# A change to a kernel

A Trainium2 kernel in raw Bass. Each change is traced through the code before it is run; then its result is given, and at the end why.

## The inputs

From the reference program:

~~~python
D_MODEL = 1024
BATCH = 1
SEQ = 256
DEPTH = 2
CHUNK = 64
D_MIX = D_MODEL
D_A = 3 * D_MIX // 8
A_BLOCK_DIM = 64
A_BLOCKS = D_A // A_BLOCK_DIM
CONV_WIDTH = 4
RG_C = 8.0
B_HEAD_DIM = 64
D_B = 3 * D_MIX // 8
B_HEADS = D_B // B_HEAD_DIM
Q_BLOCK = 128
D_C = D_MIX - D_A - D_B
C_GROUP = 16
C_GROUPS = D_C // C_GROUP
C_STATE = 64
N_IN = 2 * D_A + 3 * D_B + B_HEADS + D_C
D_FF = 2816
ALPHA = (2 * DEPTH) ** 0.25
BETA = (8 * DEPTH) ** -0.25
LN_EPS = 1e-5
RMS_EPS = 1e-6
kernel_name = "hybrid_rglru_fox_s5_macaron_deepnorm"
~~~

The reference program's inputs, by name, type and shape:

~~~text
x: float32 [1, 256, 1024]
ffn1_w_gate: float32 [2, 1024, 2816]
ffn1_w_up: float32 [2, 1024, 2816]
ffn1_w_down: float32 [2, 2816, 1024]
ln1_g: float32 [2, 1024]
ln1_b: float32 [2, 1024]
w_in: float32 [2, 1024, 2182]
conv_w: float32 [2, 4, 384]
conv_b: float32 [2, 384]
rg_w_a: float32 [2, 6, 64, 64]
rg_b_a: float32 [2, 384]
rg_w_x: float32 [2, 6, 64, 64]
rg_b_x: float32 [2, 384]
rg_lambda: float32 [2, 384]
fox_b_f: float32 [2, 6]
s5_a_re: float32 [2, 16, 64]
s5_a_im: float32 [2, 16, 64]
s5_log_dt: float32 [2, 16]
s5_b_re: float32 [2, 16, 64, 16]
s5_b_im: float32 [2, 16, 64, 16]
s5_c_re: float32 [2, 16, 16, 64]
s5_c_im: float32 [2, 16, 16, 64]
s5_d: float32 [2, 256]
s5_w_glu: float32 [2, 256, 256]
mix_norm_g: float32 [2, 1024]
w_out: float32 [2, 1024, 1024]
ln2_g: float32 [2, 1024]
ln2_b: float32 [2, 1024]
ffn2_w_gate: float32 [2, 1024, 2816]
ffn2_w_up: float32 [2, 1024, 2816]
ffn2_w_down: float32 [2, 2816, 1024]
ln3_g: float32 [2, 1024]
ln3_b: float32 [2, 1024]
~~~

## The kernel

This version passes the check below. Parts that the changes do not touch are left out, as marked.

~~~python
from contextlib import ExitStack
from collections import namedtuple
import math
import concourse.bass as bass
from concourse import mybir
ALU = mybir.AluOpType
ACT = mybir.ActivationFunctionType
F32 = mybir.dt.float32
F32R = mybir.dt.float32r
I32 = mybir.dt.int32
P = 128
DEPTH, SEQ, DM, DFF = 2, 256, 1024, 2816
# ... lines 13 to 17 left out
CGROUP, CSTATE = 16, 64
S5_TILES = (DC // CGROUP) * CSTATE // P
BLK = 4
NBLK = SEQ // BLK
CH = 2 * CGROUP
# ... lines 23 to 74 left out
def trunk(nc, x, w, out):
    ctx = ExitStack()
    with ctx:
# ... lines 78 to 88 left out
        xT_f = sb("xT_f", [P, 2, 4, P])
        xtok = sb("xtok", [P, TT, DM])
        xn = sb("xn", [P, TT, DM])
        lngb = sb("lngb", [P, 2, DM])
        act_hi = sb("act_hi", [P, ACT_TILES, SEQ], F32R)
        act_lo = sb("act_lo", [P, ACT_TILES, SEQ], F32R)
        bn = sb("bn", [P, TT, 2, 6])
        mv = sb("mv", [P, TT, 2])
        std = sb("std", [P, TT])
        rstd = sb("rstd", [P, TT])
        ident = sb("ident", [P, P])
        mask = sb("mask", [P, SEQ])
        tri = sb("tri", [P, SEQ])
        ones = sb("ones", [P, 2])
        eps = sb("eps", [P, 2])
        gidx = sb("gidx", [P, 1], I32)
        gbit = sb("gbit", [P, 1], I32)
        oddg = sb("oddg", [P, 2])
        parR = sb("parR", [P, P])
        par = sb("par", [P, P])
        dtrow = sb("dtrow", [P, 2])
        ct = sb("ct", [P, S5_TILES, NBLK])
        st = sb("st", [P, S5_TILES, NBLK])
        dec = sb("dec", [P, S5_TILES, NBLK])
        u4 = sb("u4", [P, S5_TILES, NBLK + 1])
        cpow = sb("cpow", [P, 2, S5_TILES, BLK + 1, CH])
        kst = sb("kst", [P, S5_TILES, BLK * CH])
        dd = sb("dd", [P, S5_TILES])
        pq = sb("pq", [P, 26, 8])
        rg = sb("rg", [P, 16, 3])
        wrg = sb("wrg", [P, 2, 3, P])
        wglu = sb("wglu", [P, 2, DC])
        bf = sb("bf", [P, HEADS])
        ax = sb("ax", [P, 3, SEQ + 3])
        qT = sb("qT", [P, 3, SEQ])
        kpad = sb("kpad", [P, HEADS, SEQ])
        mixbuf = sb("mixbuf", [P, 9, SEQ])
        uT = sb("uT", [P, 2, SEQ])
        xa, xa_r = shared("xa", "xa_r", [P, 3, SEQ])
        rgbuf, rgbuf_r = shared("rgbuf", "rgbuf_r", [P, 9, SEQ])
        gin, gin_r = shared("gin", "gin_r", [P, 2, 2 * SEQ])
        gs = sb("gs", [P, 2, SEQ])
        flog = sb("flog", [P, TT, HEADS])
        fx = sb("fx", [P, 8, TT, HEADS])
        logf = sb("logf", [P, TT, HEADS])
        mx = sb("mx", [P, HEADS, 2])
        nmx = sb("nmx", [P, HEADS, 2])
        rsum = sb("rsum", [P, HEADS, 2])
        rrec = sb("rrec", [P, HEADS, 2])
        gstd = sb("gstd", [P, 3, TT])
        grstd = sb("grstd", [P, 3, TT])
        silu = gs[:, :, :].rearrange("p a n -> p (a n)")
        hid = uT[:, :, :].rearrange("p a n -> p (a n)")
        gg, osq = mixbuf[:, 0:3, :], mixbuf[:, 3:6, :]
        vv = mixbuf[:, 6:9, :].rearrange("p a n -> p (a n)").rearrange("p (t n) -> p t n", t=TT)
        ig, av, th = (rgbuf[:, 3 * i:3 * i + 3, :] for i in range(3))
        bpow = mixbuf[:, 0:8, :].rearrange("p a n -> p (a n)").rearrange("p (r i n) -> p r i n", r=2, i=S5_TILES)
        bst = rgbuf[:, 0:8, :].rearrange("p a n -> p (a n)").rearrange("p (r i n) -> p r i n", r=2, i=S5_TILES)
        wp = fx[:, :, :, :].rearrange("p a t n -> p (a t n)")[:, 0:40].rearrange("p (a n) -> p a n", a=5)
        gflat = gin[:, :, :].rearrange("p a n -> p (a n)")
        cexp = gflat[:, 0:512].rearrange("p (a b c n) -> p a b c n", a=2, b=2, c=2)
        bnat = gflat[:, 512:768].rearrange("p (a i n) -> p a i n", a=2, i=8)
        cnat = gflat[:, 768:1024].rearrange("p (a b n) -> p a b n", a=2, b=2)
        dgd = xa[:, 2, :].rearrange("p (i n) -> p i n", i=S5_TILES)
        crow = mixbuf[:, 3, :]
        btmp = xa[:, 0:2, :].rearrange("p a (b c) -> p (a b) c", c=CGROUP).rearrange("p (a b) c -> p a b c", a=4)
        ptmp = xn[:, 0, :].rearrange("p (a i n) -> p a i n", a=4, i=S5_TILES)
        ksb = xn[0:CH, 1, :].rearrange("p (i n) -> p i n", i=S5_TILES)
        s5_t = xn[:, :, :].rearrange("p t n -> p (t n)").rearrange("p (a n) -> p a n", a=4)
# ... lines 158 to 163 stand in the diff
            return qT[:, 2, :] if p == 2 else qf[:, p, :]
        def head_rows(h):
            return slice(64 * (h % 2), 64 * (h % 2) + 64)
        def decay_row(h):
            return 64 * (1 - h % 2)
        def hid_tiles(q):
            if q == PAIRS - 1:
                return xa_r[:, 0:2, :], gin_r[:, 0, :].rearrange("p (a n) -> p a n", a=2)
            o = 2 * (q % 2)
            return act_hi[:, o:o + 2, :], act_lo[:, o:o + 2, :]
        def out_tile(tile):
            if tile == ACT_TILES:
                return rgbuf_r[:, 3, :], rgbuf_r[:, 6, :]
            o = tile if tile < ACT_TILES else tile - ACT_TILES - 1
            return act_hi[:, o, :], act_lo[:, o, :]
        squared = (gs, osq, ig)
        banks = ctx.enter_context(nc.psum_tensor("bank", [P, 8, 512], F32))
        bank = [banks[:, i, :] for i in range(8)]
        def sem(name):
            return ctx.enter_context(nc.semaphore(name))
        x_loaded = [sem(f"x_loaded{t}") for t in range(TT)]
        const_pool = sem("const_pool")
        const_vec = sem("const_vec")
        raw_loaded = [sem(f"raw_loaded{s}") for s in range(RING)]
        hi_done = sem("hi_done")
        lo_done = sem("lo_done")
        pieces_used = sem("pieces_used")
        lngb_loaded = sem("lngb_loaded")
        params_loaded = sem("params_loaded")
        x0_transposed = sem("x0_transposed")
        x_in_hi = sem("x_in_hi")
        x_in_lo = sem("x_in_lo")
        rows_final = sem("rows_final")
        c_turned = sem("c_turned")
        cpow_ready = sem("cpow_ready")
        b_turned = sem("b_turned")
        bst_ready = sem("bst_ready")
        k_summed = sem("k_summed")
        k_evac = sem("k_evac")
        k_diag = sem("k_diag")
        kst_ready = sem("kst_ready")
        u4_ready = sem("u4_ready")
        s_summed = sem("s_summed")
        y_summed = sem("y_summed")
        y_gelu = sem("y_gelu")
        half_loaded = sem("half_loaded")
        half_hi = sem("half_hi")
        half_lo = sem("half_lo")
        out_ready = sem("out_ready")
        stored = sem("stored")
        table_loaded = sem("table_loaded")
        dt_spread = sem("dt_spread")
        par_turned = sem("par_turned")
        par_ready = sem("par_ready")
        ys_gelu = sem("ys_gelu")
        glu_ready = sem("glu_ready")
        glu_sig = sem("glu_sig")
        sqrt_done = sem("sqrt_done")
        gate_gelu = sem("gate_gelu")
        c_ready = sem("c_ready")
        q_ones = sem("q_ones")
        f_evac = sem("f_evac")
        oc_done = sem("oc_done")
        decay_tanh = sem("decay_tanh")
        c_evac = sem("c_evac")
        Layer = namedtuple("Layer", (
            "par_v", "par_a", "tab_step", "tok_ready", "hid_turned", "silu_done", "hid_done", "hid_hi", "hid_lo", "y_ready", "ln_v", "mv_ready", "std_ready", "xn_ready",
            "xT_turned", "xT_affine", "xT_hi_done", "xT_lo_done", "xtok_step", "z_half", "z_evac",
            "conv_first", "conv_step", "gates_ready", "gate_sig", "decay_done",
# ... lines 233 to 250 left out
        def last_rows_read(engine, L, n, t, half):
            if (n, t) == (2, 1):
                engine.wait_ge(x_in_lo, L * 4 + 4 + 2)
            elif n or t:
                engine.wait_ge(of_layer[L].xT_lo_done, 4 * n + 2 * t)
        LN_NAMES = ("ln1", "ln2", "ln3")
# ... lines 257 to 273 left out
        def _(sp):
# ... lines 275 to 280 left out
            def load(n, src, k, width, cols=slice(None)):
                if n >= RING:
                    sp.wait_ge(pieces_used, n - RING + 1)
                sp.dma_start(piece(raw, n, k, width)[:, :, cols], src).then_inc(raw_loaded[slot(n)], 16)
            def small(L):
# ... lines 286 to 288 left out
                todo = [(dtrow[96:104, :], w["s5_log_dt"].rearrange("l (t g) -> l t g", g=2)[L]),
                        (dd[0:CH, :], w["s5_d"].rearrange("l (i p) -> l p i", p=CH)[L])]
                for name, key in rows.items():
                    src = w[key]
                    if name == "conv_w":
                        src = src.rearrange("l k (t n) -> l (k t) n", n=P)
                    elif key in ("s5_a_re", "s5_a_im"):
                        src = src.rearrange("l (r g) s -> l r (g s)", g=2)
                    else:
                        src = src.rearrange("l (r n) -> l r n", n=P)
                    todo.append((parR[ROW[name]:ROW[name] + src.shape[1], :], src[L]))
# ... lines 300 to 310 left out
            def ffn(L, f):
                base = L * LAYER_N
                todo = small(L) if f == 0 else []
                def some_params(n):
                    if todo and L == 0:
                        sp.wait_ge(const_pool, 11)
                    for dst, src in todo[:n]:
                        sp.dma_start(dst, src).then_inc(params_loaded, 16)
# ... lines 319 to 365 left out
        def _(pool):
# ... lines 367 to 391 left out
            for L in range(DEPTH):
# ... lines 393 to 397 left out
                def load_gb(n):
                    for h, k in enumerate("gb"):
                        src = w[f"{LN_NAMES[n]}_{k}"][L]
                        src = src.rearrange("(o n) -> o n", o=1).to_broadcast([P, DM])
                        pool.dma_start(lngb[:, h, :], src).then_inc(lngb_loaded, 16)
# ... lines 403 to 453 left out
                tab(pool.tensor_tensor(btmp[:, 1], bnat[:, 1], ci, ALU.mult), settle=False)
                tab(pool.tensor_tensor(btmp[:, 2], bnat[:, 1], cr, ALU.mult), settle=False)
                tab(pool.tensor_tensor(btmp[:, 3], bnat[:, 0], ci, ALU.mult), settle=False)
                last = slice((BLK - 1) * CH, BLK * CH)
                tab(pool.memset(bpow[:, :, :, last], 0.0))
                for half in range(2):
                    rows = slice(64 * half, 64 * half + 64)
                    cols = slice(last.start + CGROUP * half, last.start + CGROUP * half + CGROUP)
                    tab(pool.tensor_tensor(bpow[rows, 0, :, cols], btmp[rows, 0], btmp[rows, 1], ALU.subtract),
                        settle=False)
                    tab(pool.tensor_tensor(bpow[rows, 1, :, cols], btmp[rows, 2], btmp[rows, 3], ALU.add),
                        settle=half == 1)
                ar, ai = spread(22, CH), spread(23, CH)
                def times_a(re, im, re_out, im_out, sign):
                    tab(pool.tensor_tensor(ptmp[:, 0], re, ar, ALU.mult), settle=False)
                    tab(pool.tensor_tensor(ptmp[:, 1], im, ai, ALU.mult), settle=False)
                    tab(pool.tensor_tensor(ptmp[:, 2], im, ar, ALU.mult), settle=False)
                    tab(pool.tensor_tensor(ptmp[:, 3], re, ai, ALU.mult))
                    tab(pool.tensor_tensor(re_out, ptmp[:, 0], ptmp[:, 1], ALU.subtract if sign > 0 else ALU.add),
                        settle=False)
                    tab(pool.tensor_tensor(im_out, ptmp[:, 2], ptmp[:, 3], ALU.add if sign > 0 else ALU.subtract))
                for b in range(BLK - 1, 0, -1):
                    old, new = slice(b * CH, (b + 1) * CH), slice((b - 1) * CH, b * CH)
                    times_a(bpow[:, 0, :, old], bpow[:, 1, :, old], bpow[:, 0, :, new], bpow[:, 1, :, new], 1)
                assert tabs[0] == TAB_B, tabs
                pool.wait_ge(cpow_ready, 2 * L + 2)
                for b in range(BLK):
                    times_a(cpow[:, 0, :, b, :], cpow[:, 1, :, b, :], cpow[:, 0, :, b + 1, :], cpow[:, 1, :, b + 1, :], -1)
                assert tabs[0] == TAB_CPOW, tabs
                tab(pool.tensor_scalar(dec[:, :, 1:], spread(25, NBLK - 1), 1.0, 1.0, ALU.mult, ALU.mult), settle=False)
                cw, sw = pq[:, 10, :], pq[:, 11, :]
                def double():
                    nonlocal cw, sw
                    tab(pool.tensor_tensor(wp[:, 2, :], cw, cw, ALU.mult), settle=False)
                    tab(pool.tensor_tensor(wp[:, 3, :], sw, sw, ALU.mult), settle=False)
                    tab(pool.tensor_tensor(wp[:, 4, :], cw, sw, ALU.mult))
                    tab(pool.tensor_tensor(wp[:, 0, :], wp[:, 2, :], wp[:, 3, :], ALU.subtract), settle=False)
                    tab(pool.tensor_tensor(wp[:, 1, :], wp[:, 4, :], wp[:, 4, :], ALU.add))
                    cw, sw = wp[:, 0, :], wp[:, 1, :]
                double()
                double()
                n = 1
                while n < NBLK:
                    cb = cw.rearrange("p (a o) -> p a o", o=1).to_broadcast([P, 8, n])
                    sbr = sw.rearrange("p (a o) -> p a o", o=1).to_broadcast([P, 8, n])
                    t0, t1 = ptmp[:, 0, :, 0:n], ptmp[:, 1, :, 0:n]
                    tab(pool.tensor_tensor(ct[:, :, n:2 * n], ct[:, :, 0:n], cb, ALU.mult), settle=False)
                    tab(pool.tensor_tensor(st[:, :, n:2 * n], st[:, :, 0:n], cb, ALU.mult), settle=False)
                    tab(pool.tensor_tensor(t0, st[:, :, 0:n], sbr, ALU.mult), settle=False)
                    tab(pool.tensor_tensor(t1, ct[:, :, 0:n], sbr, ALU.mult))
                    tab(pool.tensor_tensor(ct[:, :, n:2 * n], ct[:, :, n:2 * n], t0, ALU.subtract), settle=False)
                    tab(pool.tensor_tensor(st[:, :, n:2 * n], st[:, :, n:2 * n], t1, ALU.add))
                    double()
                    n *= 2
                assert tabs[0] == TAB_DONE, tabs
                affine(0)
                scale_residual()
                pool.wait_ge(ly.xT_lo_done, 4)
                pool.memset(qf[:, :, :], 1.0).then_inc(q_ones, 1)
                def attn_scale(h):
                    pool.wait_ge(ly.rrec_done, h + 1)
                    pool.tensor_scalar(prob[h % 2][:, 0:P], prob[h % 2][:, 0:P], rrec[:, h, 0:1], 1.0, ALU.mult,
                                       ALU.mult).then_inc(ly.pn_done, 1)
                    pool.tensor_scalar(prob[h % 2][:, P:], prob[h % 2][:, P:], rrec[:, h, 1:2], 1.0, ALU.mult,
                                       ALU.mult).then_inc(ly.pn_done, 1)
                def squares(g, src, n):
                    for t in range(n):
                        if g == 1:
                            pool.wait_ge(ly.rg_v, RG_V_GATED + t)
                        elif g == 2:
# ... lines 524 to 529 stand in the diff
                squares(0, lambda t: uT[:, t, :], 2)
                attn_scale(2)
                attn_scale(3)
                attn_scale(4)
                attn_scale(5)
                squares(1, lambda t: gg[:, t, :], 3)
                squares(2, head_out, 3)
                pool.wait_ge(ly.pv_done, HEADS)
                load_gb(1)
                affine(1)
                scale_residual()
                load_gb(2)
                if L < DEPTH - 1:
                    affine(2)
        @block.scalar
        def _(act):
            A = nc.scalar
            def split_hi(n, cols=slice(None)):
                act.wait_ge(raw_loaded[slot(n)], loaded(n))
                A.activation(piece(whi, n, 8, PC)[:, :, cols], piece(raw, n, 8, PC)[:, :, cols], ACT.Copy).then_inc(hi_done, 1)
            act.wait_ge(const_pool, 11)
            A.activation(std[:, 0:1], eps[:, 0:1], ACT.Silu).then_inc(table_loaded, 1)
            for e in range(4):
                act.wait_ge(x0_transposed, e + 1)
                A.activation(xT_hi[:, 4 * (e % 2):4 * (e % 2) + 4, (e // 2) * P:(e // 2 + 1) * P],
                             bank[X_BANKS[e]][:, :].rearrange("p (a n) -> p a n", a=4), ACT.Copy).then_inc(x_in_hi, 1)
                if e == 1:
                    act.wait_ge(half_loaded, 16)
                    A.activation(whi[:, 0, 0:4 * PC], raw[:, 0, 0:4 * PC], ACT.Copy).then_inc(half_hi, 1)
            act.wait_ge(raw_loaded[0], 16)
            A.activation(whi[:, 0, 4 * PC:], raw[:, 0, 4 * PC:], ACT.Copy).then_inc(hi_done, 1)
            for L in range(DEPTH):
                ly, prev = of_layer[L], of_layer[L - 1] if L else None
                base = L * LAYER_N
                def ahead(n):
                    if n < DEPTH * LAYER_N:
                        split_hi(n)
                def silu_rows(f, t):
                    if t == 0:
                        act.wait_ge(ly.tok_ready, 2 * f + 1)
                    else:
                        act.wait_ge(pieces_used, used(L, gate_pos(f, 0)))
                    cols = slice(t * PC, (t + 1) * PC)
                    A.activation(silu[:, cols], bank[TOK_BANKS[t][0]][:, 0:PC], ACT.Silu).then_inc(ly.silu_done, 1)
                def silu_pair(f, q):
                    act.wait_ge(pieces_used, used(L, gate_pos(f, q)))
                    A.activation(silu, bank[4][:, :], ACT.Silu).then_inc(ly.silu_done, 1)
                def hidden_hi(f, q):
                    if q == 0:
                        act.wait_ge(ly.hid_turned, f + 1)
                        src = bank[7][:, :]
                    else:
                        act.wait_ge(ly.hid_done, silu_count(f, q))
                        src = hid
                    if 2 <= q < PAIRS - 1:
                        act.wait_ge(pieces_used, used(L, down_pos(f, q - 2)))
                    A.activation(hid_tiles(q)[0], src.rearrange("p (a n) -> p a n", a=2), ACT.Copy)\
                        .then_inc(ly.hid_hi, 1)
                def ffn(f):
                    silu_rows(f, 0)
                    ahead(base + gate_pos(f, 1))
                    silu_rows(f, 1)
                    ahead(base + up_pos(f, 1))
                    ahead(base + down_pos(f, 0))
                    hidden_hi(f, 0)
                    for q in range(1, PAIRS - 2):
                        if q == 2 and f == 0:
                            exponentials()
                            outputs_in()
                        silu_pair(f, q)
# ... lines 600 to 638 left out
                def responses_in():
                    for n in range(2):
                        act.wait_ge(k_summed, 2 * L + n + 1)
                        A.activation(ksb[:, 4 * n:4 * n + 4, :], bank[5 + 2 * n][0:CH, :], ACT.Copy).then_inc(k_evac, 1)
                def responses():
                    act.wait_ge(k_diag, L + 1)
                    for b in range(BLK):
                        A.activation(kst[b * CH:(b + 1) * CH, :, b * CH:], ksb[:, :, 0:(BLK - b) * CH], ACT.Copy)\
# ... lines 647 to 683 left out
                def ahead_mix(m):
                    split_hi(base + MIX_BASE + m + LEAD)
# ... lines 686 to 690 left out
                def evac(e, dst, fn=ACT.Copy, **kw):
                    z_wait(e)
                    A.activation(dst, bank[z_bank(e)][:, 0:SEQ], fn, **kw).then_inc(ly.z_evac, 1)
                def blocks_in():
                    z_wait(5)
                    src = bank[z_bank(4)].rearrange("p (q j s) -> p q j s", q=2, s=BLK)
                    for i in range(4):
                        for b in range(BLK):
                            A.activation(u4[b * CH:(b + 1) * CH, i::4, 1:], src[i * CH:(i + 1) * CH, :, :, b], ACT.Copy)\
                                .then_inc(u4_ready, 1)
                def s5_gelu():
                    act.wait_ge(y_summed, L + 1)
                    A.activation(gin[:, 0, :], bank[2][:, :], ACT.Gelu_apprx_tanh).then_inc(y_gelu, 1)
# ... lines 704 to 719 left out
                    A.activation(flog[:, t, :], bank[2 * t + 1][:, DB - PC:VT_W], ACT.Copy).then_inc(f_evac, 1)
                    A.activation(vv[:, t, PC:], bank[2 * t + 1][:, 0:DB - PC], ACT.Copy).then_inc(ly.z_evac, 1)
                def conv_tap(f):
                    act.wait_ge(ly.z_evac, 5 + f)
                    A.activation(xa[:, f, :], ax[:, f, 0:SEQ], ACT.Identity, bias=prow("conv_b", f),
                                 scale=prow("conv_w", f)).then_inc(ly.conv_first, 1)
                def gate_sigmoids(f):
                    act.wait_ge(ly.gates_ready, f + 1)
                    A.activation(av[:, f, :], bank[3][:, 0:SEQ], ACT.Sigmoid, bias=prow("b_a", f)).then_inc(ly.gate_sig, 1)
                    A.activation(ig[:, f, :], bank[3][:, SEQ:], ACT.Sigmoid, bias=prow("b_x", f)).then_inc(ly.gate_sig, 1)
                    act.wait_ge(ly.gate_sig, 2 * f + 1)
                    A.activation(th[:, f, :], av[:, f, :], ACT.Tanh, scale=rg[:, 13, f:f + 1]).then_inc(decay_tanh, 1)
                def decays():
                    act.wait_ge(decay_tanh, 3 * L + 3)
                    for f in range(3):
                        A.activation(av[:, f, :], av[:, f, :], ACT.Exp, scale=rg[:, 14, f:f + 1]).then_inc(ly.decay_done, 1)
                def out_hi(tile, src):
                    if tile >= ACT_TILES:
                        act.wait_ge(ly.ob_evac, tile - ACT_TILES + 1)
                    if tile > ACT_TILES:
                        act.wait_ge(pieces_used, used(L, MIX_BASE + 9))
                    if 2 <= tile < 5:
                        act.wait_ge(ly.rg_v, RG_V_GATED + tile - 2)
                    g = {0: 6, 1: 7}.get(tile, tile - 2)
                    A.activation(out_tile(tile)[0], src, ACT.Copy, scale=prow("mix_g", g)).then_inc(ly.o_hi, 1)
                def group_std(g, n):
                    act.wait_ge(ly.ss_ready, g + 1)
                    A.activation(gstd[:, g, :], bank[2][:, 0:TT], ACT.Sqrt, bias=eps[:, 1:2], scale=1.0 / n)\
                        .then_inc(ly.gstd_done, 1)
                def attn_exp(h):
                    act.wait_ge(ly.nmx_done, h + 1)
                    A.activation(prob[h % 2][:, 0:P], prob[h % 2][:, 0:P], ACT.Exp, bias=nmx[:, h, 0:1],
                                 accum_out=rsum[:, h, 0:1]).then_inc(ly.p_done, 1)
                    A.activation(prob[h % 2][:, P:], prob[h % 2][:, P:], ACT.Exp, bias=nmx[:, h, 1:2],
                                 accum_out=rsum[:, h, 1:2]).then_inc(ly.p_done, 1)
                def attn_turn(h):
                    act.wait_ge(ly.pt_ready, h + 1)
                    if h >= 2:
                        act.wait_ge(ly.pv_done, h - 1)
                    A.activation(probT[h % 2], bank[4][:, 0:384], ACT.Copy).then_inc(ly.pt_evac, 1)
                def attn_out(p):
                    act.wait_ge(ly.pv_done, 2 * p + 2)
                    A.activation(head_out(p), bank[5][:, 0:SEQ], ACT.Copy).then_inc(ly.ob_evac, 1)
                ahead_mix(0)
                values_out(0)
                ahead_mix(1)
                values_out(1)
                ahead_mix(2)
                blocks_in()
                act.wait_ge(ly.f_v, 1)
                A.activation(fx[:, 1], fx[:, 0], ACT.Abs).then_inc(ly.f_a, 1)
                act.wait_ge(ly.f_a, 1)
                A.activation(fx[:, 2], fx[:, 1], ACT.Exp, scale=-1.0).then_inc(ly.f_a, 1)
                ahead_mix(3)
                evac(6, ax[:, 0, 3:])
                conv_tap(0)
                evac(7, ax[:, 1, 3:])
                conv_tap(1)
                ahead_mix(4)
                evac(8, ax[:, 2, 3:])
                conv_tap(2)
                evac(9, gg[:, 0, :])
                act.wait_ge(c_ready, L + 1)
                A.activation(crow[0:HEADS, :], bank[4][0:HEADS, 0:SEQ], ACT.Copy, scale=-1.0).then_inc(c_evac, 1)
                ahead_mix(5)
                query_out(10, 0)
                gate_sigmoids(0)
                key_out(11, 0)
                ahead_mix(6)
                ahead_mix(7)
# ... lines 790 to 798 stand in the diff
                gate_sigmoids(2)
                act.wait_ge(glu_ready, L + 1)
                A.activation(gin[:, :, 0:SEQ], bank[2][:, :].rearrange("p (a n) -> p a n", a=2), ACT.Sigmoid)\
                    .then_inc(glu_sig, 1)
                attn_turn(1)
                decays()
                attn_exp(2)
                attn_exp(3)
                query_out(14, 2)
                act.wait_ge(ly.decay_done, 3)
                A.activation(osq[:, :, :], av[:, :, :], ACT.Square).then_inc(ly.decay_done, 1)
                key_out(15, 2)
                attn_turn(2)
                act.wait_ge(oc_done, 2 * L + 2)
                out_hi(0, uT[:, 0, :])
                out_hi(1, uT[:, 1, :])
                attn_out(0)
                attn_turn(3)
                ahead_mix(9)
                attn_exp(4)
                attn_exp(5)
                act.wait_ge(ly.rg_v, RG_V_OM)
                A.activation(th[:, :, :], th[:, :, :], ACT.Sqrt).then_inc(sqrt_done, 1)
                group_std(0, DC)
                evac(16, gg[:, 1, :], fn=ACT.Gelu_apprx_tanh)
                ahead_mix(10)
                attn_turn(4)
                attn_out(1)
                out_hi(2, gg[:, 0, :])
                evac(17, gg[:, 2, :], fn=ACT.Gelu_apprx_tanh)
                out_hi(3, gg[:, 1, :])
                out_hi(4, gg[:, 2, :])
                attn_turn(5)
                ahead_mix(11)
                group_std(1, DA)
                attn_out(2)
                out_hi(5, head_out(0))
                out_hi(6, head_out(1))
                out_hi(7, head_out(2))
                group_std(2, DB)
                ahead_mix(12)
                layer_norm(1)
                ffn(1)
                if L < DEPTH - 1:
                    layer_norm(2)
                else:
                    for t in range(TT):
                        act.wait_ge(ly.mv_ready, 2 * TT + t + 1)
                        A.activation(std[:, t:t + 1], mv[:, t, 1:2], ACT.Sqrt, bias=eps[:, 0:1])\
                            .then_inc(ly.std_ready, 1)
        @block.vector
        def _(vec):
            V = nc.vector
            vec.wait_ge(const_pool, 11)
            V.tensor_scalar(gbit[:, :], gidx[:, :], 4, 1, ALU.logical_shift_right, ALU.bitwise_and).then_inc(const_vec, 1)
            vec.wait_ge(const_vec, 1)
            V.tensor_scalar(oddg[:, 1:2], gbit[:, :], 1.0, None, ALU.mult).then_inc(const_vec, 1)
            vec.wait_ge(const_vec, 2)
            V.tensor_scalar(oddg[:, 0:1], oddg[:, 1:2], -1.0, 1.0, ALU.mult, ALU.add).then_inc(const_vec, 1)
            for e in range(4):
                vec.wait_ge(x_in_hi, e + 1)
                dst = (slice(None), slice(4 * (e % 2), 4 * (e % 2) + 4), slice((e // 2) * P, (e // 2 + 1) * P))
                V.tensor_tensor(xT_lo[dst], bank[X_BANKS[e]][:, :].rearrange("p (a n) -> p a n", a=4),
                                xT_hi[dst].bitcast(F32), ALU.subtract).then_inc(x_in_lo, 1)
                if e == 1:
                    vec.wait_ge(half_hi, 1)
                    V.tensor_tensor(wlo[:, 0, 0:4 * PC], raw[:, 0, 0:4 * PC], whi[:, 0, 0:4 * PC].bitcast(F32),
                                    ALU.subtract).then_inc(half_lo, 1)
            vec.wait_ge(hi_done, 1)
            V.tensor_tensor(wlo[:, 0, 4 * PC:], raw[:, 0, 4 * PC:], whi[:, 0, 4 * PC:].bitcast(F32),
# ... lines 869 to 873 left out
            for L in range(DEPTH):
# ... lines 875 to 899 left out
                def hidden_lo(f, q):
                    vec.wait_ge(ly.hid_hi, PAIRS * f + q + 1)
                    hi, lo = hid_tiles(q)
                    src = bank[7][:, :] if q == 0 else hid
                    V.tensor_tensor(lo, src.rearrange("p (a n) -> p a n", a=2), hi.bitcast(F32), ALU.subtract)\
# ... lines 905 to 967 left out
                def skip_terms():
                    at = lambda ap: ap.rearrange("p (i o) -> p i o", i=1).to_broadcast([CH, S5_TILES, CH])
                    V.tensor_tensor(dgd[0:CH, :, :], at(ident[0:CH, 0:CH]),
                                    dd[0:CH, :].rearrange("p (i o) -> p i o", o=1).to_broadcast([CH, S5_TILES, CH]),
# ... lines 972 to 974 left out
                    V.tensor_tensor(ksb[:, :, 0:CH], ksb[:, :, 0:CH], dgd[0:CH, :, :], ALU.add).then_inc(k_diag, 1)
# ... lines 976 to 1135 left out
                def ahead_mix(m):
                    split_lo(base + MIX_BASE + m + LEAD)
                def conv(f):
                    for k in range(1, 4):
                        if k == 1:
                            vec.wait_ge(ly.conv_first, f + 1)
                        else:
                            vec.wait_ge(ly.conv_step, 3 * f + k - 1)
                        V.scalar_tensor_tensor(xa[:, f, :], ax[:, f, k:k + SEQ], prow("conv_w", 3 * k + f),
                                               xa[:, f, :], ALU.mult, ALU.add).then_inc(ly.conv_step, 1)
# ... lines 1146 to 1153 left out
                sines = st[:, :, :].rearrange("p i j -> p (i j)").rearrange("p (o n) -> p o n", o=1)\
                    .to_broadcast([P, 2, 2 * SEQ])
                decay = dec[:, :, :].rearrange("p i j -> p (i j)")
                def s5_turn_back():
                    vec.wait_ge(s_summed, L + 1)
                    vec.wait_ge(ly.tab_step, TAB_DONE)
                    vec.wait_ge(ly.xtok_step, XTOK_AFFINE[0])
                    vec.wait_ge(ly.xT_turned, 4)
                    s5step(V.tensor_tensor(s5_t[:, 0:2, :], banks[:, 2:4, :], cosines, ALU.mult))
                    s5step(V.tensor_tensor(s5_t[:, 2:4, :], banks[:, 2:4, :], sines, ALU.mult))
                    s5_done()
                    s5step(V.tensor_tensor(gin[:, 0, :], s5_t[:, 0, :], s5_t[:, 3, :], ALU.add))
                    s5step(V.tensor_tensor(gin[:, 1, :], s5_t[:, 1, :], s5_t[:, 2, :], ALU.subtract))
                def s5_scans():
                    s5_done()
                    for r in range(2):
                        s5step(V.tensor_tensor_scan(s5_t[:, r, :], decay, gin[:, r, :], 0.0, ALU.mult, ALU.add))
                def s5_turn_on():
                    s5_done()
                    s5step(V.tensor_tensor(s5_t[:, 2:4, :], s5_t[:, 0:2, :], cosines, ALU.mult))
                    s5step(V.tensor_tensor(gin[:, :, :], s5_t[:, 0:2, :], sines, ALU.mult))
                    s5_done()
                    s5step(V.tensor_tensor(s5_t[:, 0, :], s5_t[:, 2, :], gin[:, 1, :], ALU.subtract))
                    s5step(V.tensor_tensor(s5_t[:, 1, :], s5_t[:, 3, :], gin[:, 0, :], ALU.add))
                    assert s5n[0] == S5_V_DONE
                rgn = [0]
                def rgstep(ins, wait=True):
                    rgn[0] += 1
                    ins.then_inc(ly.rg_v, 1)
                    if wait:
                        vec.wait_ge(ly.rg_v, rgn[0])
                def rg_mid():
                    vec.wait_ge(ly.decay_done, 4)
                    rgstep(V.scalar_tensor_tensor(th[:, :, :], osq[:, :, :], 1.0, th[:, :, :], ALU.add, ALU.mult),
                           wait=False)
                    assert rgn[0] == RG_V_OM
                    vec.wait_ge(ly.conv_step, 9)
                    rgstep(V.tensor_tensor(ig[:, :, :], ig[:, :, :], xa[:, :, :], ALU.mult))
                def rg_end():
                    vec.wait_ge(sqrt_done, L + 1)
                    rgstep(V.tensor_tensor(ig[:, :, :], ig[:, :, :], th[:, :, :], ALU.mult))
                    for f in range(3):
                        rgstep(V.tensor_tensor_scan(xa[:, f, :], av[:, f, :], ig[:, f, :], 0.0, ALU.mult, ALU.add),
                               wait=False)
                def rg_gate(f):
                    vec.wait_ge(ly.rg_v, RG_V_OM + 3 + f)
                    if f:
                        vec.wait_ge(ly.z_evac, 14 + f)
                    else:
                        vec.wait_ge(gate_gelu, L + 1)
                    rgstep(V.tensor_tensor(gg[:, f, :], gg[:, f, :], xa[:, f, :], ALU.mult), wait=False)
                fn_ = [0]
                def fstep(ins):
                    fn_[0] += 1
                    ins.then_inc(ly.f_v, 1)
                    vec.wait_ge(ly.f_v, fn_[0])
                def forget():
                    vec.wait_ge(f_evac, 2 * L + 2)
                    fstep(V.tensor_tensor(fx[:, 0], flog[:, :, :],
                                          bf[:, :].rearrange("p (o n) -> p o n", o=1).to_broadcast([P, TT, HEADS]),
                                          ALU.add))
                    fstep(V.tensor_scalar(fx[:, 3], fx[:, 0], -1.0, 0.0, ALU.mult, ALU.max))
                def forget_log():
                    vec.wait_ge(ly.f_a, 2)
                    log1p_argument(fstep, fx[:, 2], fx[:, 4], fx[:, 5], fx[:, 6], fx[:, 7])
                def forget_series():
                    log1p_series(fstep, fx[:, 5], fx[:, 6], fx[:, 7])
                    fstep(V.tensor_tensor(fx[:, 7], fx[:, 7], fx[:, 3], ALU.add))
                    fstep(V.tensor_scalar(logf[:, :, :], fx[:, 7], -1.0, None, ALU.mult))
# ... lines 1223 to 1234 stand in the diff
                        vec.wait_ge(ly.pt_ready, h - 1)
                    S = bank[6 + h % 2]
                    V.tensor_tensor_reduce(prob[h % 2][:, 0:P], S[:, 0:P], mask[:, P:], 1.0, -3e38, ALU.add, ALU.max,
                                           mx[:, h, 0:1]).then_inc(ly.l_done, 1)
                    V.tensor_tensor_reduce(prob[h % 2][:, P:], S[:, P:384], mask[:, :], 1.0, -3e38, ALU.add, ALU.max,
                                           mx[:, h, 1:2]).then_inc(ly.l_done, 1)
                    vec.wait_ge(ly.l_done, 2 * h + 2)
                    V.tensor_scalar(nmx[:, h, :], mx[:, h, :], -1.0, None, ALU.mult).then_inc(ly.nmx_done, 1)
                def attn_recip(h):
                    vec.wait_ge(ly.p_done, 2 * h + 2)
                    V.reciprocal(rrec[:, h, :], rsum[:, h, :]).then_inc(ly.rrec_done, 1)
                def out_lo(tile, src):
                    vec.wait_ge(ly.o_hi, tile + 1)
                    g = {0: 6, 1: 7}.get(tile, tile - 2)
                    hi, lo = out_tile(tile)
                    V.scalar_tensor_tensor(lo, src, prow("mix_g", g), hi.bitcast(F32), ALU.mult, ALU.subtract)\
                        .then_inc(ly.o_lo, 1)
                def group_rstd(g):
                    vec.wait_ge(ly.gstd_done, g + 1)
                    V.reciprocal(grstd[:, g, :], gstd[:, g, :]).then_inc(ly.grstd_done, 1)
                ahead_mix(0)
# ... lines 1256 to 1278 stand in the diff
                vec.wait_ge(glu_sig, L + 1)
                for m in range(2):
                    V.tensor_tensor(uT[:, m, :], gs[:, m, :], gin[:, m, 0:SEQ], ALU.mult).then_inc(oc_done, 1)
                ahead_mix(8)
                attn_recip(2)
                attn_recip(3)
                rg_mid()
                attn_logits(4)
                attn_logits(5)
                out_lo(0, uT[:, 0, :])
                out_lo(1, uT[:, 1, :])
                ahead_mix(9)
                attn_recip(4)
                attn_recip(5)
                rg_end()
                group_rstd(0)
                rg_gate(0)
                rg_gate(1)
                ahead_mix(10)
                rg_gate(2)
                out_lo(2, gg[:, 0, :])
                proj_add(0, (0, 1))
                for t in range(1, 3):
                    out_lo(2 + t, gg[:, t, :])
                proj_add(0, (2, 3))
                ahead_mix(11)
                out_lo(5, head_out(0))
                out_lo(6, head_out(1))
                group_rstd(1)
                proj_add(1, (0, 1))
                out_lo(7, head_out(2))
                group_rstd(2)
                ahead_mix(12)
                layer_norm(1)
                ffn(1)
                layer_norm(2)
        @block.tensor
        def _(pe):
            T = nc.tensor
            def mm3(out, a_hi, a_lo, b_hi, b_lo, first, last):
                T.matmul(out, a_hi, b_hi, start=first, stop=False)
                T.matmul(out, a_hi, b_lo, start=False, stop=False)
                return T.matmul(out, a_lo, b_hi, start=False, stop=last)
            def turn(dst, src):
                return T.transpose(dst, src, ident[:, :])
            pe.wait_ge(const_pool, 14)
            for t in range(TT):
                pe.wait_ge(x_loaded[t], 16)
                for b in range(2):
                    for k in range(4):
                        ins = turn(bank[X_BANKS[2 * t + b]][:, k * P:(k + 1) * P], xtok[:, t, (4 * b + k) * P:(4 * b + k + 1) * P])
                    ins.then_inc(x0_transposed, 1)
            for L in range(DEPTH):
                ly, prev = of_layer[L], of_layer[L - 1] if L else None
                base = L * LAYER_N
                def features(n, bnk):
                    pe.wait_ge(lo_done, n + 1)
                    hi, lo = piece(whi, n, 8, PC), piece(wlo, n, 8, PC)
                    for ft in range(2):
                        for k in range(KD):
                            c = slice(ft * P, (ft + 1) * P)
                            ins = mm3(bank[bnk][:, ft * SEQ:(ft + 1) * SEQ], hi[:, k, c], lo[:, k, c],
                                      xT_hi[:, k, :], xT_lo[:, k, :], k == 0, k == KD - 1)
                    ins.then_inc(pieces_used, 1)
                def rows(n, t, bnk, part=range(KD)):
                    if n == 0 and t == 0:
                        pe.wait_ge(half_lo, 1)
                    else:
                        pe.wait_ge(lo_done, n + 1)
# ... lines 1348 to 1420 left out
                def responses():
                    pe.wait_ge(ly.tab_step, TAB_CPOW)
                    for n in range(2):
                        pe.wait_ge(bst_ready, 4 * L + n + 3)
                        for i in range(4 * n, 4 * n + 4):
                            for r in range(2):
                                ins = T.matmul(bank[5 + 2 * n][0:CH, (i % 4) * P:(i % 4 + 1) * P],
                                               bpow[:, r, i, (BLK - 1) * CH:],
                                               cpow[:, r, i, 0:BLK, :].rearrange("p b c -> p (b c)"),
# ... lines 1430 to 1520 left out
                def s5_outputs():
                    pe.wait_ge(ly.s5_v, S5_V_DONE)
                    pe.wait_ge(kst_ready, 4 * L + 4)
                    for i in range(S5_TILES):
                        dst, j = bank[2][:, i * NBLK:(i + 1) * NBLK], slice(i * NBLK, (i + 1) * NBLK)
                        T.matmul(dst, kst[:, i, :], u4[:, i, 1:], start=True, stop=False)
                        for r in range(2):
                            ins = T.matmul(dst, cpow[:, r, i, 1:, :].rearrange("p b c -> p (b c)"), s5_t[:, r, j],
# ... lines 1529 to 1576 left out
                def glu():
                    pe.wait_ge(ys_gelu, 16 * L + 16)
                    for m in range(2):
                        for k in range(2):
                            ins = T.matmul(bank[2][:, m * SEQ:(m + 1) * SEQ], wglu[:, k, m * P:(m + 1) * P], gs[:, k, :],
# ... lines 1582 to 1713 left out
~~~

## The check

Each version is built for the chip and then run in the instruction-level simulator with its race detector on. The run must end, and the outputs must be finite and agree with the reference within bounds. A version can fail by a data race, a semaphore race, a deadlock, NaN or inf, wrong values, a read of memory that it has not written, or a refusal by the build. The simulator fills memory that was never written with NaN and refuses most reads of bytes that still belong to an earlier tile.

## Change 1, to the kernel above

~~~diff
--- before.py
+++ after.py
@@ -158,6 +158,11 @@
         prob = [lngb[:, 0, i * 384:(i + 1) * 384] for i in range(2)]
         probT = [lngb[:, 1, i * 384:(i + 1) * 384] for i in range(2)]
         qf = xT_f[:, :, :, :].rearrange("p c a n -> p (c a n)").rearrange("p (h n) -> p h n", h=4)
+        def block_moves(engine, i):
+            src = gin[:, 0, :].rearrange("p (q i j) -> p q i j", q=2, i=4)
+            dst = gs[:, :, :].rearrange("p q (j s) -> p q j s", s=BLK)
+            for b in range(BLK):
+                engine.tensor_copy(dst[i * CH:(i + 1) * CH, :, :, b], src[b * CH:(b + 1) * CH, :, i, :]).then_inc(ys_gelu, 1)
         def qpad(h):
             return qf[:, h, :] if h < 4 else qT[:, h - 4, :]
         def head_out(p):
@@ -524,6 +529,10 @@
                             pool.wait_ge(ly.ob_evac, t + 1)
                         pool.tensor_tensor(squared[g][:, t, :], src(t), src(t), ALU.mult)\
                             .then_inc(ly.o_sq, 1)
+                pool.wait_ge(y_gelu, L + 1)
+                for i in (2, 3):
+                    block_moves(pool, i)
+                pool.wait_ge(ys_gelu, 16 * L + 16)
                 attn_scale(0)
                 attn_scale(1)
                 pool.wait_ge(oc_done, 2 * L + 2)
@@ -790,9 +799,9 @@
                 s5_gelu()
                 A.activation(gg[:, 0, :], gg[:, 0, :], ACT.Gelu_apprx_tanh).then_inc(gate_gelu, 1)
                 gate_sigmoids(1)
-                ahead_mix(8)
                 attn_exp(0)
                 attn_exp(1)
+                ahead_mix(8)
                 query_out(12, 1)
                 key_out(13, 1)
                 attn_turn(0)
@@ -1223,12 +1232,8 @@
                     assert fn_[0] == F_V_DONE, fn_
                 def blocks_out():
                     vec.wait_ge(y_gelu, L + 1)
-                    src = gin[:, 0, :].rearrange("p (q i j) -> p q i j", q=2, i=4)
-                    dst = gs[:, :, :].rearrange("p q (j s) -> p q j s", s=BLK)
-                    for i in range(4):
-                        for b in range(BLK):
-                            V.tensor_copy(dst[i * CH:(i + 1) * CH, :, :, b], src[b * CH:(b + 1) * CH, :, i, :])\
-                                .then_inc(ys_gelu, 1)
+                    for i in (0, 1):
+                        block_moves(V, i)
                 def attn_logits(h):
                     vec.wait_ge(ly.s_ready, h + 1)
                     if h >= 2:
@@ -1256,23 +1261,23 @@
                 ahead_mix(1)
                 forget()
                 ahead_mix(2)
-                ahead_mix(3)
                 forget_log()
                 forget_series()
+                conv(0)
+                ahead_mix(3)
                 s5_turn_back()
-                conv(0)
                 s5_scans()
                 s5_turn_on()
                 conv(1)
                 conv(2)
                 ahead_mix(4)
                 ahead_mix(5)
-                blocks_out()
                 attn_logits(0)
                 attn_logits(1)
-                ahead_mix(6)
+                blocks_out()
                 attn_recip(0)
                 attn_recip(1)
+                ahead_mix(6)
                 ahead_mix(7)
                 attn_logits(2)
                 attn_logits(3)
~~~

### Trace

**Step 1. The hunks in order.**
- Hunk 1 adds `block_moves(engine, i)`. It makes four copies from `gin[:, 0, :]` to `gs`, each followed by `.then_inc(ys_gelu, 1)`.
- Hunk 2, Pool: a wait on `y_gelu`, `block_moves(pool, i)` for i = 2, 3, then a wait on `ys_gelu` at 16L+16, all before `attn_scale(0)`.
- Hunk 3, ScalarE: `ahead_mix(8)` goes behind `attn_exp(0)` and `attn_exp(1)`.
- Hunk 4, VectorE: `blocks_out` keeps only i = 0, 1.
- Hunk 5, VectorE: `conv(0)` moves before `ahead_mix(3)` and `s5_turn_back()`. `blocks_out()` moves behind `attn_logits(1)`, and `ahead_mix(6)` behind `attn_recip(1)`.

**Step 2. Names, shapes and engine rules of the copies.** `gin` and `gs` exist when the function is defined. `ys_gelu` is created later in `trunk`, but is looked up only at the call. `gin[:, 0, :]` has 2*SEQ = 512 elements, split as q=2, i=4, j=64. `gs` is [P, 2, 256], split as j=64, s=4. For i=2, b=0 the destination is partitions 64–95, [32, 2, 64] with step 4, and the source is partitions 0–31, [32, 2, 64]. The last copy, i=3, b=3, stays on 96–127. Everything is fp32 SBUF, so the Trainium skill's ban on GpSimd touching PSUM is not met. The start partitions are multiples of 32, and there is one input. The skill says no more about a GpSimd copy whose output quadrant differs from its input's; a small doubt stays. The formulas equal the removed ones, so the values are the same.

**Step 3. Are all 16 blocks still moved, and does the count hold?** VectorE makes 2×4 = 8 increments and Pool 8. In layer 0 the total is 16; in layer 1 it is 32. PE has `pe.wait_ge(ys_gelu, 16 * L + 16)`, met only when both engines have finished. Could layer-1 increments from the faster engine fill a layer-0 wait? Each engine first waits `y_gelu` at L+1 = 2. That comes from `s5_gelu` of layer 1 on ScalarE, which lies behind layer 0's `act.wait_ge(glu_ready, L + 1)`, hence behind PE's wait. Pool's own wait precedes its own layer-1 work, and VectorE's layer 1 depends on `o_sq` and `xtok_step` work by Pool. No mixed count is possible in the printed lines.

**Step 4. Pool's write of `gs`: who used those bytes before?** `silu` is a view of `gs`, written by ScalarE and read by VectorE in `ffn(0)`. VectorE previously made these writes itself. Now the order must cross engines. ScalarE's `hidden_hi` waits `ly.hid_done` for q ≥ 1, and for q = 0 `ly.hid_turned`, which follows VectorE's products. ScalarE issues `s5_gelu` after these, and Pool waits its `y_gelu`. PE also waits `s5_v` at `S5_V_DONE` before `y_summed`. The chain reaches Pool, so no race is visible.

**Step 5. Pool's read of `gin` and later overwrites.** The writer is `A.activation(gin[:, 0, :], ..., ACT.Gelu_apprx_tanh).then_inc(y_gelu, 1)`, and Pool waits for it. The next writer is the sigmoid into `gin[:, :, 0:SEQ]`, after `glu_ready`, which PE raises after `ys_gelu` reached 16L+16: both halves have been read. VectorE reads `gs[:, m, :]` after `glu_sig`, in the same chain. Pool overwrites `gs` in `squares(0)` after `oc_done` 2L+2. The skill warns that consecutive Pool instructions do not fence the eight cores; the eight copies read only ScalarE's data and write disjoint elements, and the added wait on `ys_gelu` settles them.

**Step 6. Which order did `blocks_out` lend to `attn_logits(0)`?** Its `vec.wait_ge(y_gelu, L + 1)` used to precede the first write of `prob`, a view of `lngb[:, 0]`. Pool's `affine(0)` reads `lngb` earlier. Is the write still ordered after that? `s5_turn_back` has `vec.wait_ge(ly.xtok_step, XTOK_AFFINE[0])` and is still ahead of the logits on VectorE, which closes it. Banks 6 and 7 are read behind `s_ready`. `attn_exp(0)` waits `nmx_done`, and `attn_recip(0)` waits `p_done` at 2, both unchanged.

**Step 7. `conv(0)` before `ahead_mix(3)`: can it block?** `conv(0)` waits `conv_first` 1. That needs `evac(6)`, hence the projection of tile 6, hence its split piece. The value of `LEAD` is left out. Entering `ffn`, ScalarE first uses `gate_pos(f, 0)` and only then splits `gate_pos(f, 1)`, so `ahead_mix(12)` before `ffn(1)` suggests a lead of at least 1. Two values pieces, one for 4 and 5, and then 6 and 7 makes the latter piece 3, split at `ahead_mix(2)` at the latest, still earlier. ScalarE's waits on `f_v` and `f_a` are served by `forget`, and nothing it needs before `conv_tap(0)` comes from the later VectorE code. PE's issue order there is left out. On data, `conv(0)` touches `xa[:, 0]` after ScalarE's tap wrote it, and its `conv_step` waits run 1, 2 as before. `s5_scans` starts with `s5_done()`, so losing the convolution in between costs no ordering.

**Step 8. Can the logits-before-copies order lock?** VectorE now waits `s_ready` 1 and 2 before its eight increments. If PE issued `glu()` ahead of the first logits, PE would wait on `ys_gelu`, and VectorE on PE, for ever. PE's order is left out. ScalarE consumes `attn_exp(0)`, `attn_exp(1)`, tiles 12 and 13, `attn_turn(0)`, `gate_sigmoids(2)`, and only then `glu_ready`. That suggests PE has the gate product after the first logits. The printed lines do not settle it; the residual risk sits here.

**Step 9. Pool's stop before `attn_scale(0)`.** Pool needs `y_gelu`, which ScalarE gives before `attn_exp(0)`, and VectorE's copies, which need only `s_ready` 2 and `y_gelu`. Neither needs `pn_done`. For head 0 and head 1 `attn_logits` skips its `pt_ready` wait. So no cycle goes through Pool.

**Step 10. `ahead_mix(6)` after the reciprocals, `ahead_mix(8)` after the exponentials.** With a lead of 1, `ahead_mix(6)` splits piece 7, tiles 14 and 15. It now waits for `p_done` 4, which needs `gate_sigmoids(1)` and the first two logits. The old VectorE order already put `attn_logits(1)` ahead of this split, so the logits do not depend on it. Gates of f = 1 use bank 3 and `conv` results, and ScalarE consumes them well before tile 14; PE's place for them is unseen. Piece 6 is split by `ahead_mix(5)`, still ahead. ScalarE's piece 9 split is needed by VectorE's `ahead_mix(8)`, which is behind `glu_sig`. `lo_done` and `hi_done` keep piece order.

**Step 11. Weighing.** No race, count error or bad shape appears. The riskiest new access is Pool's write of `gs` where VectorE read `silu`; `pool.wait_ge(y_gelu, L + 1)`, behind ScalarE's `hid_done` waits, closes it. A deadlock through PE's unseen issue order is the main way this could fail, and ScalarE's consumption order speaks against it. The forecast is that the version will pass.

Verdict before the run: it passes the check (chance of passing: 77 in 100).

### Result

The version passed the check. It also gave the right result on a Trainium2 chip.

## Why change 1 passed

A near version failed with a data race:

~~~text
RaceCondition: Serialization hazard (Pool instruction with Q7 core 0 reading SBUF partitions 32-47 then Pool instruction with Q7 core 2 reading SBUF partitions 32-47): the earlier instruction is Pool instruction #178 and engine Pool is only synchronized with Pool instructions through #172 when the current instruction issues; two Q7 cores both reading, or both writing, the same 16 SBUF partitions at the same time can corrupt data and hang the Pool engine (seen on trn2 hardware). Make the Pool engine wait for the earlier instruction's completion before it issues the current one.
Earlier instruction:
[cut]
~~~

From that version to this one:

~~~diff
--- before.py
+++ after.py
@@ -533,4 +533,5 @@
                 for i in (2, 3):
                     block_moves(pool, i)
+                pool.wait_ge(ys_gelu, 16 * L + 16)
                 attn_scale(0)
                 attn_scale(1)
~~~

The riskiest place is the border on Pool between the new copies and `attn_scale(0)`. They share no data, but their Q7 cores read the same partitions. A Pool operand's cores count from its start partition. In `block_moves`, `src[b * CH:(b + 1) * CH, ...]` with b = 1 starts at partition 32, so core 0 reads 32-47. `attn_scale(0)` reads `prob` on all 128 partitions, so core 2 reads 32-47. The message names these two cores on partitions 32-47 and states that two cores reading the same 16 partitions at the same time are a hazard; a skill page states that consecutive Pool instructions are no barrier between cores.

`pool.wait_ge(ys_gelu, 16 * L + 16)` keeps them apart: VectorE and Pool each add 8, so the full count needs all eight Pool copies finished. Among themselves the copies are safe: each starts at a multiple of 32, so core 0 always takes the first 16 partitions and core 1 the next 16.

The near version lacks only this wait and failed with exactly that pair of cores. The message names #178; likely it is the copy i = 3, b = 1, the sixth after #172, and the later instruction an `attn_scale` operation. What orders the copies behind earlier full-width Pool work is partly left out.

The trace in hindsight. Step 5 decided it, but only half: it cited the missing fence between Pool cores and looked just at the eight copies. Step 5 is false in "the added wait on `ys_gelu` settles them": that wait stands behind all eight and orders none of them against another; it orders them before `attn_scale(0)`. Step 9 took the wait only as a possible deadlock, and step 11 named another access as riskiest.

Step 7 is inexact in saying that `forget` serves the wait on `f_a`: ScalarE's own activations raise `f_a`, behind the `f_v` that `forget` raises. Steps 7, 8 and 10 rested on PE's left-out issue order and a guessed `LEAD`. The result settles their deadlock doubts and step 2's doubt about a copy whose output quadrant differs from its input's, on the simulator and, by its own run, on the chip.

To carry over. When work moves to Pool at a non-zero start partition, count the Q7 cores from each operand's start and compare them with the next Pool instruction's cores, even where the two share no data; a completion wait must separate different cores on the same 16 partitions.
